# A change to a kernel

A Trainium2 kernel in raw Bass. Each change is traced through the code before it is run; then its result is given, and at the end why.

## The inputs

From the reference program:

~~~python
D_MODEL = 1024
BATCH = 1
SEQ = 1024
DEPTH = 2
DEC_BATCH = 8
DEC_SEQ = 8
PAST_LEN = 4096
PAGE_SIZE = 128
MLA_HEADS = 8
NOPE_DIM = 64
ROPE_DIM = 32
QK_DIM = NOPE_DIM + ROPE_DIM
V_DIM = 64
Q_RANK = 384
KV_RANK = 256
MLA_WIDTH = MLA_HEADS * V_DIM
ROPE_THETA = 10000.0
Q_BLOCK = 128
MLA_SCALE = QK_DIM ** -0.5
GLA_HEADS = 4
GLA_DK = 32
GLA_DV = 64
GLA_KDIM = GLA_HEADS * GLA_DK
GLA_WIDTH = GLA_HEADS * GLA_DV
GLA_GATE_RANK = 16
GLA_NORMALIZER = 16.0
GLA_CHUNK = 64
MEM_HEADS = 4
MEM_HEAD_DIM = 64
MEM_WIDTH = MEM_HEADS * MEM_HEAD_DIM
N_MEM = 256
MEM_SCALE = MEM_HEAD_DIM ** -0.5
D_MIX = MLA_WIDTH + GLA_WIDTH + MEM_WIDTH
SPLIT_SIZES = (Q_RANK, KV_RANK, ROPE_DIM, MLA_WIDTH,
               GLA_KDIM, GLA_KDIM, GLA_WIDTH, GLA_GATE_RANK, GLA_WIDTH,
               MEM_WIDTH, MEM_WIDTH)
D_IN = (Q_RANK + KV_RANK + ROPE_DIM + MLA_WIDTH + GLA_KDIM + GLA_KDIM + GLA_WIDTH
        + GLA_GATE_RANK + GLA_WIDTH + MEM_WIDTH + MEM_WIDTH)
EPS = 1e-6
~~~

The reference program's inputs, by name, type and shape:

~~~text
x_prompt: float32 [1, 1024, 1024]
x_sample: float32 [8, 8, 1024]
mem_prompt: float32 [1, 256, 1024]
cache_ckv: float32 [2, 320, 128, 256]
cache_kpe: float32 [2, 320, 128, 32]
page_table: int32 [8, 32]
state_gla: float32 [2, 8, 4, 32, 64]
cache_mem_k: float32 [2, 8, 256, 4, 64]
cache_mem_v: float32 [2, 8, 256, 4, 64]
g_pre: float32 [2, 1024]
w_in: float32 [2, 1024, 2480]
g_qa: float32 [2, 384]
w_uq: float32 [2, 384, 8, 96]
g_kva: float32 [2, 256]
w_uk: float32 [2, 256, 8, 64]
w_uv: float32 [2, 256, 8, 64]
g_mla_q: float32 [2, 96]
g_mla_k: float32 [2, 96]
w_gk: float32 [2, 16, 128]
b_gk: float32 [2, 128]
g_gla_o: float32 [2, 64]
g_mem: float32 [2, 1024]
w_mem_kv: float32 [2, 1024, 512]
g_mem_q: float32 [2, 64]
g_mem_k: float32 [2, 64]
w_out: float32 [2, 1024, 1024]
~~~

## The kernel

This version passes the check below. Parts that the changes do not touch are left out, as marked.

~~~python
from contextlib import ExitStack
import concourse.bass as bass
from concourse import mybir
F32 = mybir.dt.float32
BF16 = mybir.dt.bfloat16
I32 = mybir.dt.int32
ALU = mybir.AluOpType
ACT = mybir.ActivationFunctionType
X = mybir.AxisListType.X
P = 128
D = 1024
KD = D // P
# ... lines 13 to 15 left out
DB, DT = 8, 8
TS = DB * DT
PAGES, PAGE = 32, 128
POOL = 320
H, NOPE, ROPE = 8, 64, 32
QK = NOPE + ROPE
VD = 64
QR, R = 384, 256
# ... lines 24 to 31 left out
O_KPE = O_CKV + R
# ... lines 33 to 47 left out
G = 8
NG = PAGES // G
RW = R + 1
# ... lines 51 to 60 left out
pool_step act_step dve_step kpe_rot rotT_ps rotT_evac pcT_ready pkn_ps pkn_sq pkn_red ps_ps ring_free
# ... lines 62 to 71 left out
def build(nc, a, out):
    ctx = ExitStack()
    with ctx:
# ... lines 75 to 84 left out
        ps = ctx.enter_context(nc.psum_tensor("ps", [P, 8, 512], F32))
        mix = nc.dram_tensor("mix_quarters", [DEPTH, TP, 4, P, D // 4], F32).ap()
        mix_s = nc.dram_tensor("mix_quarters_s", [DEPTH, 4, TS, D // 4], F32).ap()
        lsc = nc.dram_tensor("pages_by_quarter", [DEPTH, DB * PAGES, 4, P, R // 4], F32).ap()
# ... lines 89 to 103 left out
        rows = sb("rows", [P, R + 2 * QK + GV + 2 * MD])
        o = 0
        row = {}
        for n, w in (("g_kva", R), ("g_mla_q", QK), ("g_mla_k", QK), ("g_gla_o", GV),
# ... lines 108 to 144 left out
        U = sb("U", [P, 3 * 1024])
# ... lines 146 to 148 left out
        qt = U[:, 0:1024].rearrange("p (c n) -> p c n", c=2)
        qrz = U[:, 1024:3072].rearrange("p (q n) -> p q n", q=4)
        W = sb("W", [P, 8 * P])
# ... lines 152 to 167 left out
        low = region[:, 0:G * R].rearrange("p (h n) -> p h n", h=2)
        cring = region[:, G * R:G * R + 2 * G * RW].rearrange("p (g j n) -> p g j n", g=2, j=G)
        psb = region[:, o:o + 2 * 512].rearrange("p (b n) -> p b n", b=2)
        rotT = region[:, o + 1024:o + 1280].rearrange("p (b n) -> p b n", b=2)
        kpr = region[:, o + 1280:o + 2304].rearrange("p (b n) -> p b n", b=NG)
# ... lines 173 to 175 left out
        def pcT(q):
            q %= 6
            return pairs_r[:, q, :] if q < 3 else (pairs_x[:, q - 3, :] if q < 5 else W[:, 0:512])
        cosp = xn[:, :].rearrange("p (j n) -> p j n", j=PAGES)
        sinp = mkv[:, :, :].rearrange("p a n -> p (a n)").rearrange("p (j n) -> p j n", j=PAGES)
        rtmp = xt[:, 0:512].rearrange("p (b n) -> p b n", b=2)
        krot = xt[:, 512:1024].rearrange("p (b n) -> p b n", b=2)
# ... lines 183 to 188 left out
        qz_own = scratch[:, 11264:11840].rearrange("p (b n) -> p b n", b=DB)[:, :, 0:DT]
# ... lines 190 to 203 left out
        pst = scratch[:, 17664:18176].rearrange("p (i n) -> p i n", i=8)
# ... lines 205 to 210 left out
        late_low = scratch[:, 2 * G * RW:2 * G * RW + G * R].rearrange("p (h n) -> p h n", h=2)
        LATE = 20
# ... lines 213 to 270 left out
        def _(sp):
# ... lines 272 to 301 left out
            for L in range(DEPTH):
# ... lines 303 to 308 left out
                def page(i):
                    return sp.value_load(ptab[0:1, i:i + 1], min_val=0, max_val=POOL - 1)
                def copy_pages(i0, i1):
                    for i in range(i0, i1):
                        sp.dma_start(lsc[L, i],
                                     a["cache_ckv"][L, bass.ds(page(i), 1)].rearrange("o p (i x) -> i (o p) x", i=4)).then_inc(s.gathered, 16)
                def load_kpe(k, j0, j1, held):
                    if k >= 2 and j0 == 0:
                        sp.wait_ge(s.kpe_rot, L * DB * NG + k - 1)
                    for j in range(j0, j1):
                        held.append(page(k * G + j))
                        sp.dma_start(kpr[:, k % 2, j * ROPE:(j + 1) * ROPE],
# ... lines 321 to 327 left out
                def load_pages(k, held):
                    if k >= 2:
                        sp.wait_ge(s.ring_free, L * DB * NG + k - 1)
                    for j in range(G):
                        sp.dma_start(pages_of(k)[:, j, 0:R],
# ... lines 333 to 339 left out
                for t in range(NT):
# ... lines 341 to 359 left out
                    if t < TP:
                        sp.dma_start(out["ckv_p"][L, 0, t * P:t * P + P, :], ck[:, 0:R]).then_inc(s.ck_out, 16)
                        sp.dma_start(out["kpe_p"][L, 0, t * P:t * P + P, :], kpe[:, :]).then_inc(s.ck_out, 16)
                    else:
                        sp.dma_start(out["ckv_s"][L].rearrange("b t r -> (b t) r"), ck[0:TS, 0:R]).then_inc(s.ck_out, 16)
# ... lines 365 to 377 left out
                sp.dma_start(cosp, a["c_cosp"]).then_inc(s.x_in, 16)
# ... lines 379 to 386 left out
                for k in range(1, DB * NG):
# ... lines 388 to 414 left out
                    if LATE + 4 <= k < LATE + 4 + NG:
                        o_ = (k - LATE - 4) * (KD // NG)
                        sp.dma_start(w_out[:, o_:o_ + KD // NG, :],
                                     a["w_out"][L].rearrange("(p k) n -> p k n", k=KD)[:, o_:o_ + KD // NG, :]).then_inc(s.w_more_in, 16)
# ... lines 419 to 438 left out
                sp.wait_ge(s.kpe_rot, (L + 1) * DB * NG)
# ... lines 440 to 461 left out
                            sp.dma_start(dst[:, 512 * c:512 * c + 512], m_y[t % 2][TS * c:TS * c + TS, 0:512]).then_inc(y_out[t % 2], 16)
                    if t + 2 < NT:
                        load_x(t + 2)
                    if L + 1 < DEPTH:
                        if t == 0:
                            load_rows(L + 1)
                        if t < KD:
                            load_w_in(L + 1, t)
                        if t == 2:
                            sp.wait_ge(y_out[0], 16 * row_moves(NT * L + 1, 0))
                            sp.dma_start(x0[:, :], xmid[0]).then_inc(s.x_in, 16)
            sp.wait_ge(s.mk_out, 16 * 9)
            rows_stored(NT * DEPTH)
        @block.gpsimd
        def _(pool):
            own = Own(pool, s.pool_step)
            own(pool.memset(mhalf[:], -0.5))
            own(pool.memset(ones[:], 1.0))
            own(pool.memset(ck[:, R:RW], 1.0))
            def rsqrt(i, c, k, T):
                pool.wait_ge(s.mean_ready, i + 1)
                pool.tensor_tensor(rs[0:T, c:c + k], us[0:T, c:c + k], mhalf[0:T, 0:k], ALU.pow).then_inc(s.root_ready, 1)
            for t in range(2):
                rsqrt(mem_row(t), 32 + 12 * t, 1, P)
            for L in range(DEPTH):
                rsqrt(mean_of_x(NT * L), 0, 1, P)
                if L == 0:
                    for t in range(2):
                        rsqrt(mem_mean(0, t), 33 + 12 * t, MH, P)
                for t in range(NT):
                    n, T = NT * L + t, tok(t)
                    for i in order_of(t):
                        if t == TP and i == M_GO:
                            continue
                        if n == 0 and i in (M_CQ, M_K):
                            l = (M_CQ, M_K).index(i)
                            rsqrt(mem_mean(1, l), 9 + 8 * l, MH, P)
                        if i == M_X:
                            rsqrt(mean_of_x(n + 1), 0, 1, tok(t + 1))
                        else:
                            c, k = {M_CKV: (1, 1), M_CQ: (2, 1), M_MQ: (4, MH), M_K: (8, H), M_Q: (16, H), M_GO: (24, GH)}[i]
                            rsqrt(mean(n, i), c, k, T)
                pool.memset(U[:, 1024:3072], 0.0).then_inc(s.st_zero, 1)
                pool.wait_ge(s.table_ready, L + 1)
                n_s = NT * L + TP
                own(pool.memset(cring[:, :, :, R:RW], 1.0))
                for k in range(DB * NG):
                    g, q, n = k % NG, k % 2, L * DB * NG + k
                    if k == 1:
                        pool.wait_ge(s.gates_ps, 2 * n_s + 2)
                        pool.memset(s_bd, 0.0).then_inc(s.st_zero, 1)
                    if k == 5:
                        rsqrt(mean(NT * L + TP, M_GO), 24, GH, TS)
                    if k == 20:
                        pool.wait_ge(s.mix_ready, NT * L + TP + 1)
# ... lines 517 to 523 stand in the diff
                        pool.wait_ge(s.kk_ready, n)
                    if n >= 2:
# ... lines 526 to 534 stand in the diff
                ins.then_inc(sem, 1)
                act.wait_ge(sem, n + 1)
            own = Own(act, s.act_step)
            act.preload_act_table_set("natural_log_exp_and_others")
            def square_x(n):
                t, T = n % NT, tok(n % NT)
                act.wait_ge(s.x_in, x_in(n))
                if t:
                    tell(act.activation(pt[0:T, 1, :], xt[0:T, :], ACT.Square, accum_out=st[0:T, 0:1]), s.ssx_ready, n)
                else:
                    tell(act.activation(ws[:, 0:D], x0[:, :], ACT.Square, accum_out=st[:, 0:1]), s.ssx_ready, n)
            def square_mem(l, t):
                act.wait_ge(s.mkv_ps, (1, 2, 3, 5)[2 * l + t])
                tell(act.activation(mem_sq[2 * l + t], ps[:, t, 0:MW], ACT.Square), s.mk_ss, 2 * l + t)
            act.wait_ge(s.x_in, 16 * 3)
            for t in range(2):
                tell(act.activation(gate[:], mem_x[t], ACT.Square, accum_out=st[:, 32 + 12 * t:33 + 12 * t]), s.mkv_ss, t)
            square_x(0)
            for n in row:
                act.dma_start(row[n], a[n][0].partition_broadcast(P)).then_inc(s.rows_in, 16)
            act.dma_start(gmk_next[:], a["g_mem_k"][1].partition_broadcast(P)).then_inc(s.rows_in, 16)
            for t_, n in ((maskf, "c_mask"), (tri[:], "c_tri"), (tri_s[:], "c_tris"), (cosn[:], "c_cosn"), (sinn[:], "c_sinn"),
                          (tokmask[:], "c_tokmask")):
                act.dma_start(t_, a[n]).then_inc(s.small_in_1, 16)
            act.dma_start(ptab[:], a["page_table"].rearrange("b j -> (b j)").unsqueeze(0)).then_inc(s.small_in_1, 16)
            for t in range(2):
                square_mem(0, t)
            for L in range(DEPTH):
                act.wait_ge(s.rows_in, 16 * (7 + 6 * L))
                for t in range(NT):
                    n, T = NT * L + t, tok(t)
                    pm_ = t < TP
                    act.wait_ge(s.gvmq_ps, 2 * n + 2)
                    tell(act.activation(qk[0:T, 0, 0:MW], ps[0:T, 6, 0:MW], ACT.Square), s.mq_ss, n)
                    act.wait_ge(s.ckv_ps, n + 1)
                    tell(act.activation(qk[0:T, 1, 0:R], ps[0:T, 2, 0:R], ACT.Square, accum_out=st[0:T, 1:2]), s.ssc_ready, n)
                    act.wait_ge(s.g_ps, n + 1)
                    own(act.activation(e_a[0:T, :], ps[0:T, 4, 384:512], ACT.Abs))
                    own(act.activation(e_b[0:T, :], e_a[0:T, :], ACT.Exp, scale=-1.0))
                    tell(act.activation(e_a[0:T, :], e_b[0:T, :], ACT.Ln, bias=1.0), s.g_log, n)
                    if pm_:
                        square_x(n + 1)
                    def square_cq():
                        act.wait_ge(s.cq_ps, n + 1)
                        tell(act.activation(qk[0:T, 1, 0:QR], ps[0:T, 3, 0:QR], ACT.Square, accum_out=st[0:T, 2:3]), s.ssq_ready, n)
                    if not pm_:
                        square_cq()
                    nb = 1 if pm_ else DB
                    act.wait_ge(s.b_copied, n + 1)
                    own(act.activation(e_a[:, 0:T], cen[:, 0:T], ACT.Exp))
                    own(act.activation(e_b[:, 0:T], cen[:, 0:T], ACT.Exp, scale=-1.0))
                    own(act.activation(e_c[:, 0:T], bT[:, 0:T], ACT.Exp))
                    own(act.activation(e_d[:, 0:T], kdt[:, 0:T], ACT.Exp))
                    tell(act.activation(st[:, 40:40 + nb], us[:, 40:40 + nb], ACT.Exp), s.b_exp, n)
# ... lines 589 to 714 left out
                def act_group(k):
                    n0 = L * DB * NG + k
                    for j in range(G):
                        np_ = n0 * G + j
                        sample_step(k, j)
                        if j == (2 if k else 6):
                            act.wait_ge(s.rotT_ps, n0 + 1)
                            tell(act.copy(rotT, ps[:, 7, 0:2 * P].rearrange("p (c n) -> p c n", c=2)), s.rotT_evac, n0)
# ... lines 723 to 729 left out
                    own(act.activation(pst[:, 2, :], pst[:, 1, :], ACT.Ln))
                    tell(act.activation(pst[:, 3, :], pst[:, 2, :], ACT.Exp, scale=-0.5), s.r_exp, n0)
# ... lines 732 to 745 left out
        def _(dve):
# ... lines 747 to 753 left out
            def per_head(ap, T, h, d):
                return ap.unsqueeze(2).to_broadcast([T, h, d])
            def over_heads(ap, T, h, d):
                return ap.unsqueeze(1).to_broadcast([T, h, d])
            def rotate(dst, T, t, h, last):
                x_ = (rk[:, 0:ROPE], rk[:, ROPE:2 * ROPE]) if h == 1 else (W[:, 0:2 * P], W[:, 6 * P:8 * P])
                r1, r2 = (heads(x_[i][0:T, :], h) for i in range(2))
# ... lines 761 to 764 left out
                last(tt(dst, r2, r1, ALU.add))
# ... lines 766 to 768 left out
            for t in range(2):
                c = 32 + 12 * t
                dve.wait_ge(s.mkv_ss, t + 1)
                tell(ts(us[:, c:c + 1], st[:, c:c + 1], 1.0 / D, EPS, ALU.mult, ALU.add), s.mean_ready, mem_row(t))
# ... lines 773 to 776 left out
            def turned_mem(l, t):
                dve.wait_ge(s.mkv_xT, t + 2)
                b = 2 + 4 * t
                tell(tt(mem_T[l][t], ps[:, b:b + 2, :].rearrange("p c (k n) -> p (c k) n", k=4), per_head(gmem[l], P, KD, P), ALU.mult), s.mkv_xTe, 2 * l + t)
            def mem_heads(l, t):
# ... lines 782 to 784 left out
                own(dve.tensor_reduce(st[:, c:c + MH], heads(mem_sq[2 * l + t], MH), X, ALU.add))
                tell(ts(us[:, c:c + MH], st[:, c:c + MH], 1.0 / MD, EPS, ALU.mult, ALU.add), s.mean_ready, mem_mean(l, t))
                own(cp(mkvs[l][:, 1, MW * t:MW * t + MW], ps[:, t, MW:2 * MW]))
                dve.wait_ge(s.root_ready, mem_mean(l, t) + 1)
                own(tt(heads(mem_k[l][t], MH), heads(ps[:, t, 0:MW], MH), per_head(rs[:, c:c + MH], P, MH, MD), ALU.mult))
# ... lines 790 to 794 left out
            for L in range(DEPTH):
                own(dve.memset(S_gla[:], 0.0))
                own(dve.memset(glw[:], 0.0))
                def mean_x(t, L=L):
                    n, T = NT * L + t, tok(t)
                    dve.wait_ge(s.ssx_ready, n + 1)
                    tell(ts(us[0:T, 0:1], st[0:T, 0:1], 1.0 / D, EPS, ALU.mult, ALU.add), s.mean_ready, mean_of_x(n))
                def norm_x(t, L=L):
                    n, T = NT * L + t, tok(t)
                    x_ = xt if t else x0
                    dve.wait_ge(s.root_ready, mean_of_x(n) + 1)
                    tell(ts(x_[0:T, :], x_[0:T, :], rs[0:T, 0:1], None, ALU.mult), s.xn_ready, n)
                def turned_x(t, i, L=L):
                    n, T, w = NT * L + t, tok(t), slice(4 * i, 4 * i + 4)
                    dve.wait_ge(s.xT_ready, 2 * n + i + 1)
                    tell(tt(xT[:, w, 0:T], ps[:, x_bank(t, i), :].rearrange("p (k n) -> p k n", k=4)[:, :, 0:T], per_head(gpre[L][:, w], P, 4, T), ALU.mult), s.xT_evac, 2 * n + i)
                if L == 0:
# ... lines 812 to 823 left out
                    own(cp(U[0:DT, 2048:2048 + TS].rearrange("p (h n) -> p h n", h=H), over_heads(ident[0:DT, 0:DT], DT, H, DT)))
                    tell(cp(U[0:DT, 2048 + TS:2048 + 2 * TS].rearrange("p (b n) -> p b n", b=DB), over_heads(maskf[0:DT, 0:DT], DT, DB, DT)), s.mask_rows, 0)
# ... lines 826 to 831 left out
                for t in range(NT):
# ... lines 833 to 841 left out
                    own(dve.tensor_reduce(st[0:T, 4:8], heads(qk[0:T, 0, 0:MW], MH), X, ALU.add))
                    tell(ts(us[0:T, 4:8], st[0:T, 4:8], 1.0 / MD, EPS, ALU.mult, ALU.add), s.mean_ready, mean(n, M_MQ))
# ... lines 844 to 846 left out
                    own(tt(heads(mq[0:T, :], MH), heads(ps[0:T, 6, 0:MW], MH), per_head(rs[0:T, 4:8], T, MH, MD), ALU.mult))
# ... lines 848 to 851 left out
                    tell(ts(us[0:T, 1:2], st[0:T, 1:2], 1.0 / R, EPS, ALU.mult, ALU.add), s.mean_ready, mean(n, M_CKV))
# ... lines 853 to 855 left out
                    else:
                        own(dve.memset(mqT, 0.0))
                        for e in range(2):
                            w = slice(MD * e, MD * e + MD)
# ... lines 860 to 871 left out
                    own(cp(kpe[0:T, :], ps[0:T, 2, R:R + ROPE]))
                    tell(stt(ck[0:T, 0:R], ps[0:T, 2, 0:R], rs[0:T, 1:2], row["g_kva"][0:T], ALU.mult, ALU.mult), s.ck_ready, n)
                    dve.wait_ge(s.b_ps, n + 1)
                    nb, cl = (1, P) if pm_ else (DB, DT)
# ... lines 876 to 882 left out
                    tell(tt(kdt[:, 0:T].rearrange("p (b n) -> p b n", b=nb), per_head(us[:, 40:40 + nb], P, nb, cl), b3, ALU.subtract), s.b_copied, n)
# ... lines 884 to 888 left out
                    def decay_factors():
                        dve.wait_ge(s.b_exp, n + 1)
                        own(stt(qa[:, 0:T], ps[:, 4, 0:T], GSCALE, e_a[:, 0:T], ALU.mult, ALU.mult))
                        for h in range(GH):
                            w = slice(GK * h, GK * h + GK)
# ... lines 894 to 908 left out
                    tell(ts(us[0:T, 2:3], st[0:T, 2:3], 1.0 / QR, EPS, ALU.mult, ALU.add), s.mean_ready, mean(n, M_CQ))
                    own(tt(rk[0:T, 0:ROPE], kpe[0:T, :], kpe[0:T, :], ALU.mult))
                    own(dve.tensor_reduce(st[0:T, 3:4], rk[0:T, 0:ROPE], X, ALU.add))
# ... lines 912 to 928 left out
                    rotate(rkey[0:T, :].unsqueeze(1), T, t, 1, own)
                    dve.wait_ge(s.kn_sq, n + 1)
                    sq = pt[:, 1, :]
                    own(dve.tensor_reduce(st[0:T, 8:16], heads(sq[0:T, 0:H * NOPE], H), X, ALU.add))
                    own(ts(us[0:T, 8:16], st[0:T, 8:16], st[0:T, 3:4], 1.0 / QK, ALU.add, ALU.mult))
                    tell(ts(us[0:T, 8:16], us[0:T, 8:16], EPS, None, ALU.add), s.mean_ready, mean(n, M_K))
# ... lines 935 to 943 left out
                    if pm_:
                        own(tt(K3[:, :, 0:NOPE], heads(ps[0:T, 0, :], H), per_head(rs[0:T, 8:16], T, H, NOPE), ALU.mult))
                        own(tt(K3[:, :, 0:NOPE], K3[:, :, 0:NOPE], over_heads(row["g_mla_k"][0:T, 0:NOPE], T, H, NOPE), ALU.mult))
                        tell(tt(K3[:, :, NOPE:QK], over_heads(rkey[0:T, :], T, H, ROPE), per_head(rs[0:T, 8:16], T, H, ROPE), ALU.mult), s.k_ready, n)
# ... lines 948 to 951 left out
                    def mean_go():
                        dve.wait_ge(s.go_sq, n + 1)
                        own(dve.tensor_reduce(st[0:T, 36:40], heads(gsq, GH), X, ALU.add))
                        tell(ts(us[0:T, 24:28], st[0:T, 36:40], 1.0 / GV, EPS, ALU.mult, ALU.add), s.mean_ready, mean(n, M_GO))
                    def norm_go():
                        dve.wait_ge(s.root_ready, mean(n, M_GO) + 1)
                        own(tt(heads(GO, GH), heads(ps[0:T, 4, 0:GW], GH), per_head(rs[0:T, 24:28], T, GH, GV), ALU.mult))
                        return tt(heads(GO, GH), heads(GO, GH), over_heads(row["g_gla_o"][0:T], T, GH, GV), ALU.mult)
                    def state_gla():
                        dve.wait_ge(s.glas_ps, n_glas(n) + 1)
                        for h in range(GH):
                            w, c = slice(GK * h, GK * h + GK), slice(GV * h, GV * h + GV)
                            ins = stt(S_gla[w, c], S_gla[w, c], st[w, 40:41], ps[w, 5, c], ALU.mult, ALU.add)
# ... lines 965 to 972 left out
                    own(dve.tensor_reduce(st[0:T, 24:32], heads(sq[0:T, 0:H * QK], H), X, ALU.add))
                    tell(ts(us[0:T, 16:24], st[0:T, 24:32], 1.0 / QK, EPS, ALU.mult, ALU.add), s.mean_ready, mean(n, M_Q))
                    if not pm_:
# ... lines 976 to 978 left out
                        own(tt(cosp, cosp, over_heads(gk, P, PAGES, ROPE), ALU.mult))
                    Q3 = heads(qk[0:T, 0, :], H)
                    dve.wait_ge(s.root_ready, mean(n, M_Q) + 1)
                    for c in range(2):
                        own(tt(Q3[:, 4 * c:4 * c + 4, :], heads(ps[0:T, 2 + c, 0:4 * QK], 4), per_head(rs[0:T, 16 + 4 * c:20 + 4 * c], T, 4, QK), ALU.mult))
# ... lines 984 to 994 left out
                    if pm_:
                        dve.wait_ge(s.mo_ps, m + 1)
                        own(dve.reciprocal(us[:, 44:48], st[:, 48:52]))
                        tell(tt(heads(MO, MH), heads(ps[:, 5, 256:512], MH), per_head(us[:, 44:48], T, MH, MD), ALU.mult), s.mo_ready, m)
# ... lines 999 to 1032 left out
                        own(tt(heads(xn[:, 0:512], H), heads(ps[:, 2, :], H), per_head(us[:, 54:62], P, H, VD), ALU.mult))
# ... lines 1034 to 1039 left out
                    tell(cp(qk[0:TS, 1, 640:704].rearrange("p (h n) -> p h n", h=H), per_head(st[0:TS, 16:24], TS, H, DT)), s.qn_ready, L)
                    own(tt(sinp[:, :, 0:HALF], sinp[:, :, 0:HALF], over_heads(gk[:, HALF:ROPE], P, PAGES, HALF), ALU.mult))
                    tell(tt(sinp[:, :, HALF:ROPE], sinp[:, :, HALF:ROPE], over_heads(gk[:, 0:HALF], P, PAGES, HALF), ALU.mult), s.table_ready, L)
                def sample_step(k, j):
# ... lines 1044 to 1048 left out
                    if k == 0 and j == 3:
# ... lines 1050 to 1052 left out
                        for q in range(4):
                            w = slice(32 * q, 32 * q + 32)
                            ins = cp(qrz[w, q, :].rearrange("p (b h n) -> p b h n", b=DB, h=H),
# ... lines 1056 to 1059 left out
                    if k == 0 and j == 6:
                        dve.wait_ge(s.qt_ps, L + 1)
                        for e in range(2):
                            for c in range(2):
                                ins = cp(qt[:, c, :].rearrange("p (b h e n) -> p b h e n", b=DB, e=2, n=DT)[:, :, :, e, :],
# ... lines 1065 to 1068 left out
                    if k == 1 and j == 0:
                        dve.wait_ge(s.sn_ps, L + 1)
                        own(tt(sn, ps[0:TS, 5, 0:TS], rT, ALU.mult))
                        own(tt(sn, sn, nmask[:], ALU.add))
                        s3 = sn.rearrange("p (b n) -> p b n", b=DB)
                        own(dve.tensor_reduce(m0[0:TS, :], s3, X, ALU.max))
                        tell(tt(s3, s3, per_head(m0[0:TS, :], TS, DB, DT), ALU.subtract), s.sn_ready, L)
# ... lines 1076 to 1084 left out
                    if k == 1 and j == 5:
                        dve.wait_ge(s.pnT_ps, L + 1)
                        tell(tt(pz, over_heads(ps[0:TS, 5, 0:TS], TS, DB, TS), per_head(tokmask[:], TS, DB, TS), ALU.mult), s.pz_ready, L)
# ... lines 1088 to 1091 left out
                    if k == 3:
# ... lines 1093 to 1096 left out
                        if j == 1:
                            tell(tt(kdz, over_heads(kd[0:TS, :], TS, DB, GKD), per_head(tokmask[:], TS, DB, GKD), ALU.mult), s.kdz_ready, L)
# ... lines 1099 to 1104 left out
                    if k == 4 and j == 4:
                        dve.wait_ge(s.go_sq, n + 1)
                        own(dve.tensor_reduce(st[0:TS, 36:40], heads(gtmp[:, 0:GW], GH), X, ALU.add))
                        tell(ts(us[0:TS, 24:28], st[0:TS, 36:40], 1.0 / GV, EPS, ALU.mult, ALU.add), s.mean_ready, mean(n, M_GO))
                    if k == 4 and j == 7:
                        GO = xs[:, 0:GW]
                        dve.wait_ge(s.root_ready, mean(n, M_GO) + 1)
                        own(tt(heads(GO, GH), heads(ps[0:TS, 5, 0:GW], GH), per_head(rs[0:TS, 24:28], TS, GH, GV), ALU.mult))
                        own(tt(heads(GO, GH), heads(GO, GH), over_heads(row["g_gla_o"][0:TS], TS, GH, GV), ALU.mult))
                        tell(tt(GO, GO, gate[0:TS, 512:768], ALU.mult), s.go_ready, n)
                    if 5 <= k < 9 and j == 1:
                        q = k - 5
                        dve.wait_ge(s.glas_ps, n_glas(n) + q + 1)
                        for h in range(GH):
                            w, c = slice(GK * h, GK * h + GK), slice(GV * h, GV * h + GV)
                            sb_ = s_bd[w, 2 * q:2 * q + 2, c]
                            own(tt(sb_, sb_, per_head(st[w, 40 + 2 * q:42 + 2 * q], GK, 2, GV), ALU.mult))
                            ins = tt(sb_, sb_, ps[w, 5, :].rearrange("p (e n) -> p e n", e=2)[:, :, c], ALU.add)
# ... lines 1123 to 1129 left out
                    if k == 17 and j == 6:
                        dve.wait_ge(s.smp_exp, L + 1)
                        own(dve.reciprocal(us[:, 50:52], st[:, 48:50]))
                        tell(tt(smp, smp, per_head(us[:, 50:52], P, 2, NM), ALU.mult), s.smp_ready, L)
# ... lines 1134 to 1136 left out
                        dve.wait_ge(s.smo_ps, L + 1)
                        tell(cp(smo, ps[:, 5, :]), s.smo_evac, L)
                    if k == 19 and j == 2:
                        dve.wait_ge(s.smoT_ps, L + 1)
                        tell(tt(xs[:, GW:GW + MW], ps[0:TS, 5, 0:MW], gate[0:TS, 768:1024], ALU.mult), s.mix_ready, n)
                    if k == 20 and j == 1:
                        own(cp(gmla_s, gate[0:TS, 0:512]))
                    if k == 20 and j == 0:
                        own(tt(fold[:, 0:64], ident[:, 0:64], ident[:, 64:128], ALU.add))
                        own(cp(fold[:, 64:128], fold[:, 0:64]))
                def turn_quarters(k, q):
                    n, o_ = (L * DB * NG + k) * (G // 2) + q, 2 * R * (q % 2)
                    dve.wait_ge(low_in[q // 2], 32 + 16 * (L * DB * NG + k + 1))
                    if k == 0 and q == 3:
                        dve.wait_ge(s.gates_ps, 2 * (NT * L + TP) + 2)
                    if n >= 6:
                        dve.wait_ge(s.ps_ps, (n - 6) // (G // 2) + 1)
                    src = quarters_of(k, q // 2)[:, o_:o_ + 2 * R].rearrange("p (j u r c) -> p j u c r", j=2, u=4, c=2)
                    tell(dve.transpose(pcT(k * (G // 2) + q).rearrange("p (j c q u) -> p j u c q", j=2, c=2, u=4), src), s.pcT_ready, n)
                def turned(t):
                    n, T, p = NT * L + t, tok(t), t % 2
                    u = 4 if t < TP else 2
                    dve.wait_ge(m_in[p], 16 * (L * (NT - NT // 2 if p == 0 else NT // 2) + t // 2 + 1))
                    src = m_rows[p][:, 0:256 * u].rearrange("p (u r k) -> p u k r", u=u, k=KD)
                    tell(dve.transpose(m_T[p][:, :, 0:T].rearrange("p k (q u) -> p u k q", u=u), src), s.mT_ready, n)
                def dve_group(k):
                    n0 = L * DB * NG + k
                    if k == 0:
                        turn_quarters(0, 0)
                    for j in range(G):
                        np_ = n0 * G + j
                        sample_step(k, j)
                        if j % 2 == 0 and j + 2 < G:
                            turn_quarters(k, j // 2 + 1)
                        if j == G - 1 and k + 1 < DB * NG:
                            turn_quarters(k + 1, 0)
                        if k == DB * NG - 1 and j == G - 2:
                            turned(0)
                        if j == (0 if k else 3):
                            dve.wait_ge(s.kpe_rot, n0 + 1)
                            tell(dve.tensor_reduce(kk[:, k % 2, :], rtmp[:, 1, :].rearrange("p (j n) -> p j n", j=G), X, ALU.add), s.kk_ready, n0)
                        dve.wait_ge(s.pkn_sq, np_ + 1)
                        tell(dve.tensor_reduce(pst[:, 0, j * H:j * H + H], heads(sqb[:, j % 2, :], H), X, ALU.add), s.pkn_red, np_)
                        if k:
                            softmax(k - 1, j)
                    u3 = pst[:, 0, :].rearrange("p (j h) -> p j h", j=G)
                    own(tt(u3, u3, per_head(kk[:, k % 2, :], P, G, H), ALU.add))
                    tell(ts(pst[:, 1, :], pst[:, 0, :], 1.0 / QK, EPS, ALU.mult, ALU.add), s.pu_ready, n0)
                    dve.wait_ge(s.r_exp, n0 + 1)
                    own(tt(pst[:, 4, :], pst[:, 3, :], pst[:, 3, :], ALU.mult))
                    own(tt(pst[:, 5, :], pst[:, 4, :], pst[:, 1, :], ALU.mult))
                    own(ts(pst[:, 6, :], pst[:, 5, :], -0.5 * SCALE, 1.5 * SCALE, ALU.mult, ALU.add))
                    own(tt(pst[:, 7, :], pst[:, 3, :], pst[:, 6, :], ALU.mult))
                    sg = psb[:, k % 2, :]
# ... lines 1191 to 1198 stand in the diff
                    sg = psb[:, k % 2, :].rearrange("p (j n) -> p j n", n=P)
                    if j == 3:
                        dve.wait_ge(s.pmT_ps, n0 + 1)
                        own(dve.tensor_reduce(sm[:, 0:1], ps[:, 7, 256:384], X, ALU.max))
                        mrun = m0[:, b:b + 1]
                        own(tt(sm[:, 1:2], sm[:, 0:1], mrun, ALU.max))
                        own(tt(sm[:, 2:3], mrun, sm[:, 1:2], ALU.subtract))
                        own(ts(mrun, sm[:, 1:2], 1.0, None, ALU.mult))
                        tell(ts(dg, ident[:], sm[:, 1:2], None, ALU.mult), s.pd_ready, n0)
                    if j == 5:
                        dve.wait_ge(s.pmb_ps, n0 + 1)
                        tell(tt(sg, sg, over_heads(ps[:, 7, 384:512], P, G // 2, P), ALU.subtract), s.psub_ready, n0)
                def gather(k):
                    n0, b = L * DB * NG + k, k // NG
                    dve.wait_ge(s.ring_free, n0 + 1)
                    ab = acc[:, b, :]
                    tell(stt(ab, ab, sm[:, 3:4], ps[:, 6, 0:RW], ALU.mult, ALU.add), s.pacc_ready, n0)
                for k in range(DB * NG):
                    dve_group(k)
                    if k:
                        gather(k - 1)
                def added(t, c):
                    n, T, p, w = NT * L + t, tok(t), t % 2, slice(512 * c, 512 * c + 512)
                    dve.wait_ge(s.y_ps, n_y(L, t) + c + 1)
                    if c == 0:
                        if n >= 2:
                            dve.wait_ge(y_out[p], 16 * row_moves(n, p))
                        dve.wait_ge(mx_in[p], 16 * row_moves(n + 1, p))
                    tell(tt(m_y[p][:, w], ps[:, 2 + c, :], m_x[p][:, w], ALU.add), s.y_ready, n_y(L, t) + c)
                softmax(DB * NG - 1, 3)
                softmax(DB * NG - 1, 5)
                added(0, 0)
                turned(1)
                gather(DB * NG - 1)
                dve.wait_ge(s.fold_ps, 4 * L + 1)
                own(dve.tensor_reduce(mx2[:, 0:64], ps[0:DB, 4, 0:P].rearrange("p (e n) -> p n e", e=2), X, ALU.max))
                tell(cp(mx2[:, 64:128], mx2[:, 0:64]), s.fold_ready, 4 * L)
                dve.wait_ge(s.fold_ps, 4 * L + 2)
                tell(tt(sm[:, 8:16], m0[:], ps[:, 5, 0:DB], ALU.subtract), s.fold_ready, 4 * L + 1)
                dve.wait_ge(s.fold_exp, L + 1)
                tell(tt(sm[:, 24:32], acc[:, :, R:RW].rearrange("p b o -> p (b o)"), sm[:, 16:24], ALU.mult), s.fold_ready, 4 * L + 2)
                dve.wait_ge(s.fold_ps, 4 * L + 3)
                own(dve.reciprocal(sm[:, 32:40], ps[:, 4, 0:DB]))
                own(tt(sm[:, 32:40], sm[:, 32:40], sm[:, 16:24], ALU.mult))
                tell(tt(acc[:, :, 0:R], acc[:, :, 0:R], per_head(sm[:, 32:40], P, DB, R), ALU.mult), s.fold_ready, 4 * L + 3)
                added(0, 1)
                dve.wait_ge(s.fold_ps, 4 * L + 4)
                tell(cp(latT.rearrange("p (x b n) -> p x b n", b=DB, n=DT),
                        ps[:, 6:8, :].rearrange("p c n -> p (c n)").rearrange("p (b x n) -> p x b n", b=DB, n=DT)), s.latT_evac, L)
                added(1, 0)
                turned(2)
                dve.wait_ge(s.lo_ps, L + 1)
                tell(tt(lo_s, ps[0:TS, 5, :], gmla_s, ALU.mult), s.lo_ready, L)
                for t in range(1, NT):
# ... lines 1253 to 1263 left out
        def _(pe):
# ... lines 1265 to 1295 left out
            def project_first():
                T, last = P, KD - 1
                for k in range(KD):
# ... lines 1299 to 1307 left out
                    a_ckv = mm(ps[:, 2, 0:R + ROPE], xT[:, k, :], w_in[:, k, O_CKV:O_CKV + R + ROPE], **first)
# ... lines 1309 to 1318 left out
            for L in range(DEPTH):
                def turn_x(t, i, L=L):
# ... lines 1321 to 1324 left out
                    x_ = xt if t else x0
                    for k in range(4):
                        ins = tp(ps[:, x_bank(t, i), k * P:k * P + T], x_[0:T, (4 * i + k) * P:(4 * i + k + 1) * P], ident[0:T, 0:T])
# ... lines 1328 to 1335 left out
                if L == 0:
# ... lines 1337 to 1347 left out
                    mm(ps[0:TS, 7, 0:TS], U[0:DT, 2048:2048 + TS], U[0:DT, 2048 + TS:2048 + 2 * TS], start=True, stop=True).then_inc(s.mask_ps, 1)
# ... lines 1349 to 1353 left out
                for t in range(NT):
# ... lines 1355 to 1365 left out
                    if n:
                        pe.wait_ge(s.mix_ready, n)
                        project(ps[0:T, 2, 0:R + ROPE], T, O_CKV, R + ROPE).then_inc(s.ckv_ps, 1)
# ... lines 1369 to 1378 left out
                    if pm_:
# ... lines 1380 to 1386 left out
                        for h in range(MH):
                            w = slice(MD * (h % 2), MD * (h % 2) + MD)
# ... lines 1389 to 1400 left out
                    for c in range(2):
                        ins = tp(ps[:, 2, c * P:c * P + T], chunk(ck[0:T, 0:R], c), ident[0:T, 0:T])
# ... lines 1403 to 1527 left out
                def sample_step(k, j):
                    n = NT * L + TP
                    if k == 0 and j == 0:
                        pe.wait_ge(s.am_ready, n + 1)
                        pe.wait_ge(s.gates_exp, n_gexp(n) + 1)
                        for hp in range(4):
                            for c in range(2):
                                o_ = (hp % 2) * 256 + c * P
                                ins = tp(ps[:, 4 + hp // 2, o_:o_ + P], w_uk[:, c, hp * P:hp * P + P], ident[:])
# ... lines 1537 to 1548 left out
                    if k == 0 and j == 5:
                        pe.wait_ge(s.qnT_evac, L + 1)
                        for h in range(H):
                            w = slice(NOPE * (h % 2), NOPE * (h % 2) + NOPE)
                            for c in range(2):
                                o_ = c * 256 + (h // 2) * TS
                                ins = mm(ps[:, 4 + 2 * (h % 2), o_:o_ + TS], ukT[w, h // 2, c * P:c * P + P], qnT[w, (h // 2) * TS:(h // 2) * TS + TS], start=True, stop=True)
                        ins.then_inc(s.qt_ps, 1)
                    if k == 1 and j == 0:
                        for b in range(DB):
                            for c in range(3):
                                at, of = (cT[:, c, DT * b:DT * b + DT], qt[:, c, 64 * b:64 * b + 64]) if c < 2 else (rk[:, DT * b:DT * b + DT], qrz[:, 0, 64 * b:64 * b + 64])
                                ins = mm(ps[0:TS, 5, DT * b:DT * b + DT], of, at, start=c == 0, stop=c == 2)
# ... lines 1562 to 1586 left out
                            pe.wait_ge(s.glas_ready, n_glas(n) + q)
                        for e in range(2):
                            ins = mm(ps[:, 5, e * GW:e * GW + GW], kdz[:, 2 * q + e, :], gvs, start=True, stop=True)
                        ins.then_inc(s.glas_ps, 1)
                    if 9 <= k < 9 + DB and j == 0:
                        b = k - 9
                        if b == 0:
                            pe.wait_ge(s.glas_ready, n_glas(n) + 4)
                        else:
                            pe.wait_ge(s.smkT_evac, DB * L + b)
                        for hp in range(2):
                            for c in range(2):
                                ins = tp(ps[:, 5, hp * NM + c * P:hp * NM + c * P + P], smk[:, b, c, hp * P:hp * P + P], ident[:])
                        ins.then_inc(s.smkT_ps, 1)
                    if k == 17 and j == 0:
                        pe.wait_ge(s.smkT_evac, DB * (L + 1))
                        for b in range(DB):
                            w = slice(32 * (b % 4), 32 * (b % 4) + 32)
                            for hp in range(2):
                                ins = mm(ps[w, 5, NM * (b // 4):NM * (b // 4) + NM], mqz[:, hp, b, :], smkT[:, b, hp, :], start=hp == 0, stop=hp == 1)
                        ins.then_inc(s.smq_ps, 1)
                    if k == 18 and j == 0:
                        pe.wait_ge(s.smp_ready, L + 1)
                        for g in range(2):
                            for c in range(2):
                                o_ = 256 * g + P * c
                                ins = tp(ps[:, 5, o_:o_ + P], smp[:, g, c * P:c * P + P], ident[:])
                        ins.then_inc(s.smpT_ps, 1)
                    if k == 18 and j == 4:
                        pe.wait_ge(s.smpT_evac, L + 1)
                        for g in range(2):
                            for c in range(2):
                                for w in range(0, P, 32):
                                    ins = mm(ps[w:w + 32, 5, NM * g:NM * g + NM], smpT[:, g, c, w:w + 32], smv[:, 4 * g + w // 32, c, :], start=c == 0, stop=c == 1)
                        ins.then_inc(s.smo_ps, 1)
                    if k == 19 and j == 0:
                        pe.wait_ge(s.smo_evac, L + 1)
                        for h in range(MH):
                            for g in range(2):
                                ins = mm(ps[32 * g:32 * g + 32, 5, MD * h:MD * h + MD], sel[:, h, :], smo[:, NM * g + MD * h:NM * g + MD * h + MD], start=True, stop=True)
                        ins.then_inc(s.smoT_ps, 1)
                def keys(k, j):
                    np_ = (L * DB * NG + k) * G + j
                    pe.wait_ge(s.pcT_ready, np_ // 2 + 1)
                    if np_ >= 2:
                        pe.wait_ge(s.pkn_sq, np_ - 1)
                    page = pcT(k * (G // 2) + j // 2)
                    for c in range(2):
                        o_ = (j % 2) * R + c * P
                        ins = mm(ps[:, 2 + j % 2, :], page[:, o_:o_ + P], w_uk[:, c, :], start=c == 0, stop=c == 1)
                    ins.then_inc(s.pkn_ps, 1)
                def scores_of(k):
                    n0, b = L * DB * NG + k, k // NG
                    pe.wait_ge(s.rotT_evac, n0 + 1)
# ... lines 1641 to 1655 stand in the diff
                    pe.wait_ge(s.pp_ready, n0 + 1)
                    pe.wait_ge(nat_in[k % 2], 32 + 16 * G * (n0 // 2 + 1))
                    if n0:
                        pe.wait_ge(s.pacc_ready, n0)
                    for i in range(G):
                        e = 64 * (i % 2)
                        ins = mm(ps[e:e + 64, 6, 0:RW], psb[:, k % 2, 64 * i:64 * i + 64], pages_of(k)[:, i, :], start=i < 2, stop=i >= G - 2)
                    ins.then_inc(s.ring_free, 1)
                def maxima_T(k):
                    pe.wait_ge(s.pm_ready, L * DB * NG + k + 1)
                    tp(ps[:, 7, 256:384], pm, ident[:]).then_inc(s.pmT_ps, 1)
                def maxima_over(k):
                    pe.wait_ge(s.pd_ready, L * DB * NG + k + 1)
                    mm(ps[:, 7, 384:512], ones[:], dg, start=True, stop=True).then_inc(s.pmb_ps, 1)
                def pe_group(k):
                    n0 = L * DB * NG + k
                    if k == 0:
                        pe.wait_ge(s.q_ready, NT * L + TP + 1)
                    for j in range(G):
                        sample_step(k, j)
                        keys(k, j)
                        if j == (1 if k else 5):
                            pe.wait_ge(s.kpe_rot, n0 + 1)
                            for c in range(2):
                                ins = tp(ps[:, 7, c * P:c * P + P], krot[:, k % 2, c * P:c * P + P], ident[:])
                            ins.then_inc(s.rotT_ps, 1)
                        if j == 3 and k:
                            pe.wait_ge(s.rotT_evac, n0 + 1)
                            maxima_T(k - 1)
                        if j == 5 and k:
                            maxima_over(k - 1)
                    scores_of(k)
                    if k:
                        values(k - 1)
                for k in range(DB * NG):
                    pe_group(k)
                def project_out(t, c, k0, k1):
                    n, p = NT * L + t, t % 2
                    if k0 == 0:
                        pe.wait_ge(s.mT_ready, n + 1)
                        if t:
                            pe.wait_ge(s.y_ready, n_y(L, t - 1) + c + 1)
                    for k in range(k0, k1):
                        ins = mm(ps[:, 2 + c, :], m_T[p][:, k, :], w_out[:, k, 512 * c:512 * c + 512], start=k == 0, stop=k == KD - 1)
                    if k1 == KD:
                        ins.then_inc(s.y_ps, 1)
                pe.wait_ge(s.pkn_sq, (L + 1) * DB * NG * G)
                pe.wait_ge(s.w_more_in, 16 * (5 + NG) * (L + 1))
                project_out(0, 0, 0, 3)
                maxima_T(DB * NG - 1)
                project_out(0, 0, 3, 6)
                maxima_over(DB * NG - 1)
                project_out(0, 0, 6, 8)
                project_out(0, 1, 0, 2)
# ... lines 1710 to 1721 left out
                for b in range(DB):
                    for c in range(2):
                        o_ = (2 * b + c) * 64
                        ins = mm(ps[:, 6 + o_ // 512, o_ % 512:o_ % 512 + 64], chunk(acc[:, b, 0:R], c), fold[:, 0:64], start=True, stop=True)
# ... lines 1726 to 1749 left out
_OUTS = [("y_prompt", (1, SEQ, D)), ("y_sample", (DB, DT, D)), ("ckv_p", (DEPTH, 1, SEQ, R)),
         ("kpe_p", (DEPTH, 1, SEQ, ROPE)), ("gla_p", (DEPTH, 1, GH, GK, GV)), ("mem_k", (DEPTH, 1, NM, MH, MD)),
         ("mem_v", (DEPTH, 1, NM, MH, MD)), ("ckv_s", (DEPTH, DB, DT, R)), ("kpe_s", (DEPTH, DB, DT, ROPE)),
         ("gla_s", (DEPTH, DB, GH, GK, GV))]
def constants():
# ... lines 1755 to 1758 left out
    same = j[:, None] // DT == j[None, :] // DT
# ... lines 1760 to 1765 left out
    pos = np.concatenate([np.arange(SEQ), past + np.arange(P) % DT]).reshape(TP + 1, P).T
    cosn, sinn = tables(pos)
    cosp, sinp = tables((np.arange(PAGES)[None, :] * PAGE + i[:, None]))
    return {
# ... lines 1770 to 1773 left out
        "c_tokmask": (j[:, None] // DT == np.arange(DB)[None, :]).astype(np.float32),
        "c_cosn": np.ascontiguousarray(cosn), "c_sinn": np.ascontiguousarray(sinn),
        "c_cosp": np.ascontiguousarray(cosp), "c_sinp": np.ascontiguousarray(sinp),
# ... lines 1777 to 1792 left out
~~~

## The check

Each version is built for the chip and then run in the instruction-level simulator with its race detector on. The run must end, and the outputs must be finite and agree with the reference within bounds. A version can fail by a data race, a semaphore race, a deadlock, NaN or inf, wrong values, a read of memory that it has not written, or a refusal by the build. The simulator fills memory that was never written with NaN and refuses most reads of bytes that still belong to an earlier tile. The race detector takes semaphore waits and drains, with what follows from them, as order. Queue order serves between TensorE's matmuls and transposes, except in the row-tile case below; on another engine it does not order a compute instruction's write after an earlier compute instruction's read, whatever the distance. It also counts as data races, when nothing orders them, two engines on one PSUM bank and 32-partition quadrant, reads included; two matmuls from different row tiles of one tiling mode into one bank and quadrant; and two Pool instructions in which different Q7 cores both read or both write the same 16 partitions, the cores being counted from each operand's start partition. A wait on an engine's compute instruction covers its earlier compute instructions. Most reads of SBUF or PSUM bytes last written under another tensor's name are refused, padding included.

## Change 1, to the kernel above

~~~diff
--- before.py
+++ after.py
@@ -517,7 +517,7 @@
                         own(pool.memset(late[:, :, :, R:RW], 1.0))
                     kp = kpr[:, q, :].rearrange("p (j n) -> p j n", j=G)
                     rt = rtmp[:, 0, :].rearrange("p (j n) -> p j n", j=G)
-                    kr = krot[:, q, :].rearrange("p (j n) -> p j n", j=G)
+                    by_half = [x_.rearrange("p (r c n) -> p c r n", r=2, c=2) for x_ in (kpr[:, q, :], rtmp[:, 0, :])]
                     tab = slice(g * G, g * G + G)
                     pool.wait_ge(kpe_in[q], (64, 112)[q] + 16 * G * (n // 2 + 1))
                     if n:
@@ -526,9 +526,9 @@
                         pool.wait_ge(s.rotT_ps, n - 1)
                     own(pool.tensor_tensor(rt[:, :, 0:HALF], kp[:, :, HALF:ROPE], sinp[:, tab, 0:HALF], ALU.mult))
                     own(pool.tensor_tensor(rt[:, :, HALF:ROPE], kp[:, :, 0:HALF], sinp[:, tab, HALF:ROPE], ALU.mult))
-                    own(pool.tensor_tensor(kr, kp, cosp[:, tab, :], ALU.mult))
-                    own(pool.tensor_tensor(kr, kr, rt, ALU.add))
-                    pool.tensor_tensor(rtmp[:, 1, :], kpr[:, q, :], kpr[:, q, :], ALU.mult).then_inc(s.kpe_rot, 1)
+                    own(pool.tensor_tensor(rtmp[:, 1, :], kpr[:, q, :], kpr[:, q, :], ALU.mult))
+                    own(pool.tensor_tensor(kp, kp, cosp[:, tab, :], ALU.mult))
+                    pool.tensor_tensor(krot[:, q, :].rearrange("p (c r n) -> p c r n", c=2, r=2), by_half[0], by_half[1], ALU.add).then_inc(s.kpe_rot, 1)
         @block.scalar
         def _(act):
             def tell(ins, sem, n):
@@ -1191,8 +1191,8 @@
                     dve.wait_ge(s.ps_ps, n0 + 1)
                     if n0 >= 2:
                         dve.wait_ge(s.ring_free, n0 - 1)
-                    own(tt(sg.rearrange("p (j n) -> p j n", n=DT), ps[:, 4, :].rearrange("p (j n) -> p j n", n=DT),
-                           per_head(pst[:, 7, :], P, G * H, DT), ALU.mult))
+                    own(tt(sg.rearrange("p (c j n) -> p c j n", c=2, n=DT), ps[:, 0:2, 0:256].rearrange("p c (j n) -> p c j n", n=DT),
+                           pst[:, 7, :].rearrange("p (c j) -> p c j", c=2).unsqueeze(3).to_broadcast([P, 2, 4 * H, DT]), ALU.mult))
                     tell(dve.tensor_reduce(pm, sg.rearrange("p (j n) -> p n j", n=P), X, ALU.max), s.pm_ready, n0)
                 def softmax(k, j):
                     n0, b = L * DB * NG + k, k // NG
@@ -1641,15 +1641,16 @@
                     if k == 0:
                         pe.wait_ge(s.qt_ready, L + 1)
                     for j in range(G):
-                        page = pcT(k * (G // 2) + j // 2)
-                        for c in range(3):
+                        page, so_ = pcT(k * (G // 2) + j // 2), 64 * (j % 4)
+                        for c in range(2):
                             for half in range(0, P, 64):
-                                so = ps[half:half + 64, 4, 64 * j:64 * j + 64]
-                                if c < 2:
-                                    o_ = (j % 2) * R + c * P + half
-                                    ins = mm(so, page[:, o_:o_ + 64], qt[:, c, 64 * b:64 * b + 64], start=c == 0, stop=False)
-                                else:
-                                    ins = mm(so, rotT[:, j // 4, half:half + 64], qrz[:, j % 4, 64 * b:64 * b + 64], start=False, stop=True)
+                                o_ = (j % 2) * R + c * P + half
+                                mm(ps[half:half + 64, j // 4, so_:so_ + 64], page[:, o_:o_ + 64], qt[:, c, 64 * b:64 * b + 64], start=c == 0 and j % 4 == 0, stop=False)
+                    for c in range(2):
+                        for half in range(0, P, 64):
+                            for r in range(2):
+                                w = slice(64 * r, 64 * r + 64)
+                                ins = mm(ps[half:half + 64, r, P * c:P * c + P], rotT[w, c, half:half + 64], qrz[w, 2 * r:2 * r + 2, 64 * b:64 * b + 64], start=False, stop=c == 1)
                     ins.then_inc(s.ps_ps, 1)
                 def values(k):
                     n0, g = L * DB * NG + k, k % NG
~~~

### Trace

1. Hunks in order.
 - Pool setup: `kr` goes; `by_half` gives two permuted views, of `kpr[:, q, :]` and `rtmp[:, 0, :]`.
 - Pool body: the square into `rtmp[:, 1, :]` moves ahead, `kpr` is multiplied by `cosp` in place, and the add writes `krot[:, q, :]` in another page order and carries `kpe_rot`.
 - DVE: scores are read from `ps[:, 0:2, 0:256]` instead of bank 4.
 - PE: latent products go to banks 0 and 1, with one `start` per bank and half. The rope part becomes K=64 products from `rotT[w, c, ...]` against `qrz[w, 2*r:2*r+2, ...]`.

2. Page order. A row of `kpr` is 256 wide: page j at 32j. With "(r c n)", n = 64, so offset 128r + 64c + n holds page j = 4r + 2c + n//32. The output view "(c r n)" places it at 128c + 64r + n. Page 0 goes to 0, page 2 (r=0, c=1) to 128, page 4 (r=1, c=0) to 64, page 7 to 224. PE transposes chunk c (`krot[:, k % 2, c * P:c * P + P]`), so `rotT[64r:64r+64, c, :]` holds pages 4r+2c and 4r+2c+1, 32 rows each.

3. Do the rope products hit the right columns? For r=0, rows 0..63 meet `qrz` q=0,1; for r=1, rows 64..127 meet q=2,3. The writer fills `qrz[w, q, :]` with w = 32q.., over Pool's zeros. So q=0 selects rows 0-31 and q=1 rows 32-63, and likewise 64-95 and 96-127. The output is bank r, columns 128c + 64(q%2), meaning page 4r + 2c + q%2. The latent part puts page j in bank `j // 4` at `64 * (j % 4)`: page 6 is bank 1, column 128, which is r=1, c=1, q%2=0. Both agree. N is 2·64 = 128 on either side, and both operands start at partition 64r.

4. Do the accumulate flags hold? For bank 0, half 0: j=0, c=0 has `start` true and clears quadrants 0 and 1 of the whole bank. j=0, c=1 adds. j=1, c=0 has no start and finds clear bits in columns 64..127, so it overwrites; its c=1 adds. j=3 behaves alike. Half 64 has its own start on quadrants 2 and 3. j=4 does the same for bank 1. The rope products then add over 0:128 and 128:256, whose bits are all set. No second start cuts an open group. The c=0 rope products have `stop` false; the Trainium skill's PSUM page says the last-matmul flag has no observable effect.

5. Do different row tiles meet in one bank? Rope tile r=0 writes only bank 0 and r=1 only bank 1, for both halves and both c. The K=128 products before them use all rows, hence another tiling mode, and their row range includes both 64-row tiles. The listed PSUM conflict concerns row tiles of one mode, so it is not met. Ordering the full-row product before the row-64 tile in bank 1 rests on TensorE queue order; this remains the least certain point. The single increment sits on the last matmul, and the TensorE page says matmuls complete in program order.

6. Banks 0 and 1 at k=0: can an older reader still be there? Before `scores_of(0)`, `keys(0, 7)` waits `pkn_sq` for page 5, an ACT increment that covers ACT's earlier instructions. It also waits `pcT_ready` of pair 3, which covers DVE's earlier reads. So readers from the token tiles are past. The printed sample steps use banks 4, 5 and 6, keys use 2 and 3, values 6, transposes 7. Lines 1537 to 1548 and 1562 to 1586 are left out.

7. Middle trip, k=9: PE must not restart banks 0 and 1 before DVE has read group 8. DVE's read is `own`'d in the tail of `dve_group(8)`. `turn_quarters(9, 1)` to `turn_quarters(9, 3)` follow in DVE order, and PE's `keys(9, 7)` waits for pair 3's `pcT_ready`. Ordered. In the last trip, k=31, `maxima_T(31)` waits `pm_ready`, issued after the read, before PE proceeds to later banks' users. DVE itself waits `ps_ps` n0+1 before reading.

8. DVE operands: the input is [P, 2, 32, 8] with a bank stride of 512 elements; the output is `sg` with the same shape, 2·32·8 = 512; the factor is `pst[:, 7, :]` as [P, 2, 32] broadcast over 8. Page 4c + jj at head h has factor index 32c + 8jj + h, matching j·H + h. There is one PSUM input and at most three free dims. Legal.

9. Pool, within one group: the rotated products read `kpr` and are `own`'d; then the square reads it, `own`'d; only then is `kp` overwritten, `own`'d; the add follows. The square therefore sees raw keys, as before. Cosine and half-swapped sine terms reach the sum unchanged, and the add's views have three free dims in SBUF.

10. Is the final add exposed, no longer being `own`'d? It reads `rtmp[:, 0, :]`, and the next group's first instruction writes there. Pool queue order does not settle a write after a read. For n=1 Pool first executes `pool.wait_ge(s.kk_ready, n)`. DVE increments that for group 0 only after `dve.wait_ge(s.kpe_rot, n0 + 1)`, which is the add's own completion. The chain recurs for every n and across layers, so the write is ordered.

11. Other users. PE's transpose waits `kpe_rot` n0+1, now directly on the `krot` writer. DVE's reduce of `rtmp[:, 1, :]` is covered as an earlier, `own`'d instruction. Overwriting `rtmp[:, 1, :]` is guarded by the same `kk_ready`; `krot[:, q]` by `rotT_ps` n-1. SP reloads `kpr` after `kpe_rot`, now the last reader of `kpr`; the layer end waits `(L + 1) * DB * NG`. `rotT` is rewritten by ACT only after `rotT_ps` of the next group, which follows these matmuls in PE order.

12. Weighing: no fault was found in the page order, flags, banks or waits. The riskiest new access is the write to `rtmp[:, 0, :]` after the un-`own`'d add, closed by `pool.wait_ge(s.kk_ready, n)`. The remaining doubt is the mixture of full-row and 64-row products in bank 1, and unprinted users of banks 0 and 1. The forecast is a pass.

Verdict before the run: it passes the check (chance of passing: 84 in 100).

### Result

The version passed the check. It also gave the right result on a Trainium2 chip.

## Why change 1 passed

A near version failed with a data race:

~~~text
PsumBankConflict: PSUM bank conflict (core 0): PE WRITE(ps) and the earlier PE WRITE(ps) both use PSUM bank 0, partitions 0-31, and nothing orders them: the earlier instruction is PE instruction #2538 and engine PE is only synchronized with PE instructions through #2501. PSUM collision: two Tensor Engine matmuls from different row tiles (stationary operands at SBUF partitions 0 and 64, tiling mode 64x64) write the same PSUM bank quadrant (partitions 0-63 and 0-63) without ordering. The PE array runs different row tiles of one tiling mode concurrently; on trn2 this is NRT error 1004 (PSUM_COLLISION) at 4 or more fp32 columns per matmul and silently wrong sums at 1-2 columns.
[cut]
~~~

From that version to this one:

~~~diff
--- before.py
+++ after.py
@@ -518,5 +518,5 @@
                     kp = kpr[:, q, :].rearrange("p (j n) -> p j n", j=G)
                     rt = rtmp[:, 0, :].rearrange("p (j n) -> p j n", j=G)
-                    kr = krot[:, q, :].rearrange("p (j n) -> p j n", j=G)
+                    by_half = [x_.rearrange("p (r c n) -> p c r n", r=2, c=2) for x_ in (kpr[:, q, :], rtmp[:, 0, :])]
                     tab = slice(g * G, g * G + G)
                     pool.wait_ge(kpe_in[q], (64, 112)[q] + 16 * G * (n // 2 + 1))
@@ -527,7 +527,7 @@
                     own(pool.tensor_tensor(rt[:, :, 0:HALF], kp[:, :, HALF:ROPE], sinp[:, tab, 0:HALF], ALU.mult))
                     own(pool.tensor_tensor(rt[:, :, HALF:ROPE], kp[:, :, 0:HALF], sinp[:, tab, HALF:ROPE], ALU.mult))
-                    own(pool.tensor_tensor(kr, kp, cosp[:, tab, :], ALU.mult))
-                    own(pool.tensor_tensor(kr, kr, rt, ALU.add))
-                    pool.tensor_tensor(rtmp[:, 1, :], kpr[:, q, :], kpr[:, q, :], ALU.mult).then_inc(s.kpe_rot, 1)
+                    own(pool.tensor_tensor(rtmp[:, 1, :], kpr[:, q, :], kpr[:, q, :], ALU.mult))
+                    own(pool.tensor_tensor(kp, kp, cosp[:, tab, :], ALU.mult))
+                    pool.tensor_tensor(krot[:, q, :].rearrange("p (c r n) -> p c r n", c=2, r=2), by_half[0], by_half[1], ALU.add).then_inc(s.kpe_rot, 1)
         @block.scalar
         def _(act):
@@ -1647,10 +1647,9 @@
                                 o_ = (j % 2) * R + c * P + half
                                 mm(ps[half:half + 64, j // 4, so_:so_ + 64], page[:, o_:o_ + 64], qt[:, c, 64 * b:64 * b + 64], start=c == 0 and j % 4 == 0, stop=False)
-                    for e in range(2):
+                    for c in range(2):
                         for half in range(0, P, 64):
-                            for c in range(2):
-                                r = (c + e) % 2
+                            for r in range(2):
                                 w = slice(64 * r, 64 * r + 64)
-                                ins = mm(ps[half:half + 64, c, P * r:P * r + P], rotT[w, c, half:half + 64], qrz[w, 2 * r:2 * r + 2, 64 * b:64 * b + 64], start=False, stop=True)
+                                ins = mm(ps[half:half + 64, r, P * c:P * c + P], rotT[w, c, half:half + 64], qrz[w, 2 * r:2 * r + 2, 64 * b:64 * b + 64], start=False, stop=c == 1)
                     ins.then_inc(s.ps_ps, 1)
                 def values(k):
~~~

The new rope products contract over 64 rows, so `rotT[w, c, ...]` and `qrz[w, ...]` start at partition 0 for r=0 and at 64 for r=1: two row tiles of one mode. The rule, stated by the message and by the skill's PSUM page, is that different row tiles of one tiling mode must not write one bank and quadrant unordered.

The line that keeps it is the destination `ps[half:half + 64, r, P * c:P * c + P]`: row tile 0 writes only bank 0 and row tile 1 only bank 1, for both c and both halves.

The near version wrote `ps[half:half + 64, c, P * r:P * r + P]` with `r = (c + e) % 2`. Bank 0, partitions 0-63, received r=0 at e=0 and r=1 at e=1, with three other products between and no wait. That fits "bank 0", "SBUF partitions 0 and 64" and "64x64"; likely this pair.

Bank r is correct only because Pool now writes `krot` as "(c r n)" from the "(r c n)" views: page 4r + 2c + i lies at 128c + 64r + 32i, so chunk c, rows 64r onward, holds pages of bank r, where the latent products put pages 4r to 4r+3. Before the change the rope products used all 128 rows with zero-padded `qrz`, so they had no row tiles.

The trace in hindsight. Step 5 decided the case: "rope tile r=0 writes only bank 0 and r=1 only bank 1", and steps 2 and 3 show that the page order makes that right. Step 12 ranked the write to `rtmp[:, 0, :]` as riskiest; it is closed by `kk_ready` as step 10 says, while the near version's run points to the row tiles. Step 6 takes `pkn_sq` as "an ACT increment"; that line is left out, as are some users of banks 0 and 1, which step 12 says. The clean run and the right result on the chip settle the doubt over full-row products followed by 64-row ones in one bank, for this order of instructions.

To carry over. When a TensorE contraction is cut into row tiles that start at different partitions, list for each tile every bank and quadrant it writes, and check that no two tiles of that mode share one without a wait. If the bank is chosen by row tile, recheck that the operand's data order was permuted to match.
